# A change to a kernel

A Trainium2 kernel in raw Bass. Each change is traced through the code before it is run; then its result is given, and at the end why.

## The inputs

From the reference program:

~~~python
D_MODEL = 2048
BATCH = 1
SEQ = 128
DEPTH = 1
DEC_BATCH = 1
DEC_SEQ = 512
PAST_LEN = 128
GRID_W = 64
N_MOD = 6
EPS = 1e-6
DN_HEADS = 8
DN_DK = 128
DN_DV = 128
DN_CHUNK = 64
CONV_K = 3
QK_W = DN_HEADS * DN_DK
V_W = DN_HEADS * DN_DV
GM_GROUPS = 8
GM_CH = 128
GM_WIDTH = GM_GROUPS * GM_CH
GM_CHUNK = 128
N_IN = 2 * QK_W + 2 * V_W + 4 * DN_HEADS + 2 * GM_WIDTH + 2 * D_MODEL
PEER_HEADS = 8
PEER_NKEYS = 128
PEER_EXPERTS = PEER_NKEYS * PEER_NKEYS
PEER_DKEY = 256
PEER_TOPK = 16
PEER_TOKEN_BLOCK = 128
kernel_name = "hybrid_deltanet_gmlp_peer_diffusion_step"
_drawn_inputs = setup_inputs
def setup_inputs(seed: int = 0) -> dict:
    key = jax.random.key(seed)
    ks = jax.random.split(key, 32)
    f32 = jnp.float32
    L, D = DEPTH, D_MODEL
    nrm = lambda k, shape, scale: jax.random.normal(k, shape, f32) * scale
    dt = jnp.exp(jax.random.uniform(ks[11], (L, 2, DN_HEADS), f32, np.log(1e-3), np.log(1e-1)))
    return {
        'x_prompt': nrm(ks[0], (BATCH, SEQ, D), 1.0),
        'x_sample': nrm(ks[1], (DEC_BATCH, DEC_SEQ, D), 1.0),
        'state_delta': nrm(ks[2], (DEC_BATCH, DEPTH, 2, DN_HEADS, DN_DK, DN_DV), DN_DK ** -0.5),
        'c': nrm(ks[3], (DEC_BATCH, D), 1.0),
        'c_ctx': nrm(ks[4], (D,), 1.0),
        'w_mod': nrm(ks[5], (L, D, N_MOD * D), D ** -0.5),
        'b_mod': nrm(ks[6], (L, N_MOD * D), 0.02),
        'norm_mix': 1.0 + nrm(ks[7], (L, D), 0.02),
        'w_in': nrm(ks[8], (L, D, N_IN), D ** -0.5),
        'conv_w': nrm(ks[9], (L, CONV_K, 2 * QK_W + V_W), CONV_K ** -0.5),
        'dn_a_log': jnp.log(jax.random.uniform(ks[10], (L, 2, DN_HEADS), f32, 1.0, 16.0)),
        'dn_dt_bias': dt + jnp.log(-jnp.expm1(-dt)),
        'dn_norm': 1.0 + nrm(ks[12], (L, DN_DV), 0.02),
        'gm_norm': 1.0 + nrm(ks[13], (L, GM_WIDTH), 0.02),
        'gm_w_s': nrm(ks[14], (L, GM_GROUPS, GM_CHUNK, GM_CHUNK), GM_CHUNK ** -0.5),
        'gm_b_s': 1.0 + nrm(ks[15], (L, GM_GROUPS, GM_CHUNK), 0.02),
        'w_branch_a': nrm(ks[16], (L, V_W, D), V_W ** -0.5),
        'w_branch_b': nrm(ks[17], (L, GM_WIDTH, D), GM_WIDTH ** -0.5),
        'w_out': nrm(ks[18], (L, D, D), D ** -0.5),
        'norm_ffn': 1.0 + nrm(ks[19], (L, D), 0.02),
        'peer_w_query': nrm(ks[20], (L, D, PEER_HEADS, PEER_DKEY), D ** -0.5),
        'peer_sub_keys': nrm(ks[21], (L, PEER_HEADS, 2, PEER_NKEYS, PEER_DKEY // 2), (PEER_DKEY // 2) ** -0.5),
        'peer_u': nrm(ks[22], (L, PEER_EXPERTS, D), D ** -0.5),
        'peer_v': nrm(ks[23], (L, PEER_EXPERTS, D), PEER_HEADS ** -0.5),
        'norm_final': 1.0 + nrm(ks[24], (D,), 0.02),
    }
def setup_inputs(seed=0):
    import zlib
    import numpy as np
    out = dict(_drawn_inputs(seed))
    spreads = {}
    factors = {'dn_norm': 22.505,
     'gm_norm': 20.016,
     'gm_b_s': 22.832,
     'norm_ffn': 10.89,
     'norm_final': 8.146}
    for name, (base, spread) in spreads.items():
        noise = np.random.default_rng([zlib.crc32(name.encode()), seed]).standard_normal(out[name].shape)
        drawn = base * np.exp(spread * noise) if base else spread * noise
        out[name] = __import__('jax').numpy.asarray(drawn.astype(out[name].dtype))
    for name, factor in factors.items():
        out[name] = (out[name] * factor).astype(out[name].dtype)
    return out
~~~

## The kernel

This version passes the check below. Parts that the changes do not touch are left out, as marked.

~~~python
import math
from contextlib import ExitStack
import numpy as np
import concourse.bass as bass
from concourse import mybir
from concourse.alu_op_type import AluOpType as ALU
ACT = mybir.ActivationFunctionType
AX_X = mybir.AxisListType.X
F32 = mybir.dt.float32
I32 = mybir.dt.int32
U32 = mybir.dt.uint32
P = 128
# ... lines 13 to 23 left out
COL = 512
# ... lines 25 to 32 left out
M_FIRST = 2 * D // COL
# ... lines 34 to 195 left out
def mod_tile(pe, t, m):
    n, kq = m // 4, m % 4
    pe.wait_ge(t.mod_full[m % 3], 16 * (m // 3 + 1))
    if kq == 0:
        after(pe, t.mod_copied, n)
    modulate(pe, t.ps[:, 6, :], t, 4 * kq, t.mod_slot[m % 3], kq == 0, kq == 3).then_inc(t.mod_used, 1)
# ... lines 202 to 287 left out
                                       op0=ALU.mult, op1=ALU.add).then_inc(t.rows_used, 1)
    else:
        nc.vector.tensor_scalar(total, rows, seg.weight[:, p:p + 1], None, ALU.mult).then_inc(t.rows_used, 1)
def use_rows(dve, nc, t, rows):
    for e in rows:
        slot, full, landed = t.place[e]
        dve.wait_ge(full, landed)
        if turns(t, e):
            weigh(dve, nc, t, e)
        use_row(dve, nc, t, e, slot)
def gelu_rows(act, nc, t, rows):
    for e in rows:
        if turns(t, e):
            seg, _, _ = of_row(t, e)
            act.wait_ge(t.rows_used, e)
            nc.scalar.activation(seg.dots, seg.dots, ACT.Gelu_apprx_tanh).then_inc(t.gelu_done, 1)
def modulation(nc, t, a):
    groups = M_FIRST
    tiles = 4 * groups
    x = [t.m[:, DD:DD + D]] + [t.m[:, C + i * D:C + (i + 1) * D] for i in range(NB - 1)]
    normed = x[0:1] + [t.m[:, o:o + D] for o in (DD + D, DD + 2 * D, DD + 3 * D, E + D)]
    c, l = t.group[:2]
    turns_at = {24: range(0, 2), 25: range(2, 4), 26: range(4, 6), 27: range(6, 8), 28: range(8, 11), 29: range(11, 14),
                30: range(14, 16)}
    lat_kept, ctx_kept, input_turned = (t.sem("mo_" + n) for n in ("lat_kept", "ctx_kept", "input_turned"))
    row_enc = t.m[0:2, BG:BG + (NB - 1) * D // 2].rearrange("p (b n) -> p b n", b=NB - 1)
    which = t.m[0:2, BG + 4096:BG + 4096 + P]
    col_enc = t.m[:, BG + 5120:BG + 5120 + D // 2]
    part = [t.m[:, E + i * COL:E + (i + 1) * COL] for i in range(2)]
    bias = t.m[:, E + 1024:E + 1024 + 2 * KD]
    cond_in, pos_in, small_done, sel_step = (t.sem("mo_" + n) for n in ("cond_in", "pos_in", "small_done", "sel_step"))
    copied, turned, row_ps, row_read, rows_in = (t.sem("mo_" + n) for n in (
        "copied", "turned", "row_ps", "row_read", "rows_in"))
    x_done, sumsq, rstd, xn_done, biased = (t.sem("mo_" + n) for n in ("x_done", "sumsq", "rstd", "xn_done", "biased"))
    ss, root, inv = t.stat[:, 48:53], t.stat[:, 53:58], t.stat[:, 58:63]
    with nc.Block() as block:
        @block.sync
        def _(sp):
            sp.dma_start(t.cond[:], a["cond"]).then_inc(cond_in, 16)
            sp.dma_start(t.ident[:], a["c_ident"]).then_inc(cond_in, 16)
            for n in range(tiles):
                load_tile(sp, t, a["w_mod"], n, n)
            for n in range(4):
                load_tile(sp, t, a["w_qkv"], tiles + n, n)
        @block.scalar
        def _(act):
            act.wait_ge(cond_in, 32)
            act.wait_ge(small_done, 1)
            nc.scalar.activation(t.scond[:, :, 0:2], t.cond[:], ACT.Silu).then_inc(small_done, 1)
            act.dma_start(row_enc, a["c_row_enc"]).then_inc(pos_in, 16)
            act.dma_start(which, a["c_which"]).then_inc(pos_in, 16)
            act.dma_start(col_enc, a["c_col_enc"]).then_inc(pos_in, 16)
            for b in range(NB):
                act.dma_start(x[b], a["x"][b]).then_inc(rows_in, 16)
            act.dma_start(t.tri[:], a["c_tri"]).then_inc(t.x_in, 16)
            act.dma_start(t.small[:, 1:33], a["c_small"]).then_inc(t.x_in, 16)
            act.dma_start(t.small[:, 33:34], a["dn_norm"]).then_inc(t.x_in, 16)
            act.dma_start(t.cw[:], a["conv_w"]).then_inc(t.x_in, 16)
            act.dma_start(t.gate_const[:, 0:16], a["a_log"].partition_broadcast(P)).then_inc(t.x_in, 16)
            act.dma_start(t.gate_const[:, 16:32], a["dt_bias"].partition_broadcast(P)).then_inc(t.x_in, 16)
            act.dma_start(t.stat[:, 32:48], a["norm_mix"]).then_inc(t.x_in, 16)
            act.dma_start(bias, a["b_mod_t"]).then_inc(t.x_in, 16)
            def copy(n):
                tile_done(act, t, 4 * n + 3)
                after(act, turned, n - 1)
                nc.scalar.activation(part[n % 2], t.ps[:, n % 2, :], ACT.Copy).then_inc(copied, 1)
            for b in range(NB):
                copy(b)
                if b:
                    act.wait_ge(row_read, 2 * b)
                    act.wait_ge(x_done, b)
                else:
                    act.wait_ge(rows_in, 16 * NB)
                nc.scalar.activation(t.ps[:, 4:8, :].rearrange("p a n -> p (a n)"), x[b],
                                     ACT.Square, accum_out=ss[:, b:b + 1]).then_inc(sumsq, 1)
                act.wait_ge(sumsq, b + 1)
            act.wait_ge(rstd, 1)
            nc.scalar.activation(root, root, ACT.Sqrt).then_inc(rstd, 1)
            for n in range(NB, groups):
                copy(n)
# ... lines 368 to 374 stand in the diff
            nc.scalar.activation(t.gate_const[:, 0:16], t.gate_const[:, 0:16], ACT.Exp).then_inc(t.init, 1)
        @block.tensor
        def _(pe):
            def turn(n):
                pe.wait_ge(copied, n + 1)
                for j in range(4):
                    o = 2 * (4 * n + j)
                    mm = pe.matmul(t.ps[:, 2, o:o + 2], part[n % 2][:, j * P:(j + 1) * P], t.sel[:, 0:2],
                                   start=True, stop=True)
                mm.then_inc(turned, 1)
            def encode(i):
                if i == 0:
                    pe.wait_ge(pos_in, 48)
                else:
                    pe.wait_ge(row_read, i)
                pe.matmul(t.ps[:, 3, :], which, row_enc[:, i // 2, i % 2 * COL:(i % 2 + 1) * COL],
                          start=True, stop=True).then_inc(row_ps, 1)
            def turn_input(k):
                pe.wait_ge(xn_done, NB)
                after(pe, lat_kept, k - 1)
                after(pe, ctx_kept, k - 1)
                for b in range(NB):
                    out = t.ps[:, 4 + k % 2, (b - 1) * P:b * P] if b else t.ps[:, 6 + k % 2, 0:P]
                    mm = pe.transpose(out, normed[b][:, k * P:(k + 1) * P], t.ident[:])
                mm.then_inc(input_turned, 1)
            pe.wait_ge(small_done, 2)
            pe.wait_ge(sel_step, 3)
            for n in range(groups):
                after(pe, copied, n - 1)
                for kq in range(4):
                    tile_full(pe, t, 4 * n + kq)
                    mm = modulate(pe, t.ps[:, n % 2, :], t, 4 * kq, tile_slot(t, 4 * n + kq), kq == 0, kq == 3)
                    mm.then_inc(t.tile_done, 1)
                    if 13 <= 4 * n + kq < 21:
# ... lines 409 to 416 stand in the diff
            nc.vector.memset(t.scond[:], 0.0).then_inc(small_done, 1)
            nc.vector.memset(t.ones[:], 1.0).then_inc(t.init, 1)
            nc.vector.memset(t.eps, EPS).then_inc(t.init, 1)
            nc.vector.memset(t.q_log, -0.5 * math.log(P)).then_inc(t.init, 1)
            dve.wait_ge(cond_in, 32)
            nc.vector.tensor_tensor(t.sel[:], t.ident[:, 0:32], t.ident[:, 32:64], ALU.add).then_inc(sel_step, 1)
            for j in (2, 3):
                dve.wait_ge(sel_step, j - 1)
                nc.vector.tensor_tensor(t.sel[:], t.sel[:], t.ident[:, 32 * j:32 * j + 32], ALU.add).then_inc(sel_step, 1)
            dve.wait_ge(rows_in, 16 * NB)
            dve.wait_ge(pos_in, 48)
            for b in range(1, NB):
                for i in range(2):
                    dve.wait_ge(row_ps, 2 * b + i - 1)
                    cols = x[b][:, i * COL:(i + 1) * COL]
                    nc.vector.tensor_tensor(cols, t.ps[:, 3, :], cols, ALU.add).then_inc(row_read, 1)
                nc.vector.tensor_tensor(x[b][:, D // 2:D], x[b][:, D // 2:D], col_enc, ALU.add).then_inc(x_done, 1)
            dve.wait_ge(sumsq, NB)
            nc.vector.tensor_scalar(root, ss, 1.0 / D, EPS, ALU.mult, ALU.add).then_inc(rstd, 1)
            dve.wait_ge(rstd, 2)
            nc.vector.reciprocal(inv, root).then_inc(rstd, 1)
            dve.wait_ge(rstd, 3)
            for b in range(NB):
                nc.vector.tensor_scalar(normed[b], x[b], inv[:, b:b + 1], None, ALU.mult).then_inc(xn_done, 1)
            for k in range(KD):
                dve.wait_ge(input_turned, k + 1)
                nc.vector.tensor_copy(c.h[:, k, :], t.ps[:, 6 + k % 2, 0:P]).then_inc(ctx_kept, 1)
            dve.wait_ge(turned, groups)
            dve.wait_ge(t.x_in, 16 * 8)
            for i, out in ((0, t.shift1), (1, t.scale1)):
                nc.vector.tensor_tensor(out[:], t.ps[:, 2, 2 * KD * i:2 * KD * (i + 1)].rearrange("p (k c) -> p k c", c=2),
                                        wide(bias[:, KD * i:KD * (i + 1)], 2), ALU.add).then_inc(biased, 1)
            dve.wait_ge(biased, 2)
            nc.vector.scalar_tensor_tensor(out=t.scale1[:], in0=t.scale1[:], scalar=1.0, in1=wide(t.stat[:, 32:48], 2),
                                           op0=ALU.add, op1=ALU.mult).then_inc(t.init, 1)
        @block.gpsimd
        def _(pool):
            pool.wait_ge(row_read, 2 * (NB - 1))
            pool.wait_ge(x_done, NB - 1)
            pool.wait_ge(t.tile_done, tiles - 3)
            for m in range(3):
                mod_load(pool, t, a, m)
    t.tiles += tiles
def qkv(nc, t, a, g, block):
    nt, nb, ctx = g.nt, g.nb, g.ctx
    h, heads = g.h, g.heads
    y = [g.d(i * nt, nt) for i in range(2)]
    s = [g.d((2 + i) * nt, nt) for i in range(2)]
    sq, norm = g.d(4 * nt, nt), g.d(5 * nt, nt)
    wg = g.d(6 * nt, KD * 32).rearrange("p (k n) -> p k n", k=KD)
    gate_part = g.d(6 * nt + KD * 32, nt)
    blocks = slice(g.first, g.first + nb)
    beta, log_decay, beg, gl = (x[:, blocks, :] for x in (t.beta, t.log_decay, t.beg, t.g))
    consts_in, conv_step, psum_read, silu_done, sq_done, norm_ps, norm_step, qk_done, gates_ps, gates = (
        t.sem("qk_" + n) for n in ("consts_in", "conv_step", "psum_read", "silu_done", "sq_done", "norm_ps", "norm_step",
                                   "qk_done", "gates_ps", "gates"))
    first_staged, scaled = t.sem("qk_first_staged"), t.sem("qk_scaled")
    tiles, normed = 3 * H, 2 * H
    behind = take(t, [0] * tiles if ctx else [2] + [4, 5] * 10 + [4, 2, 0], 6)
    q, sums, raws = (18, 5, 4) if ctx else (4, 6, 7)
    raw = t.ps[:, raws, 0:32 * nb].rearrange("p (b n) -> p b n", b=nb)
    @block.sync
    def _(sp):
        sp.dma_start(wg.rearrange("p k n -> p (k n)"), a["w_gates"]).then_inc(consts_in, 16)
        sp.dma_start(g.d(4096, 2304), a["c_masks"]).then_inc(consts_in, 16)
        for n in range(4, tiles):
            load_tile(sp, t, a["w_qkv"], n, n)
        sp.wait_ge(consts_in, 32)
    @block.gpsimd
    def _(pool):
        for n in range(tiles):
            if ctx:
                mod_feed(pool, t, a, n)
            else:
                if 1 <= n <= normed:
                    pool.wait_ge(norm_step, 2 * n)
                    nc.gpsimd.tensor_tensor(heads[:, n - 1, :], s[(n - 1) % 2], norm, ALU.mult).then_inc(qk_done, 1)
                if n == 0:
                    pool.wait_ge(t.index_done, 2)
                gather_rows(pool, nc, t, a, behind, n)
# ... lines 497 to 1008 left out
def branches(nc, t, a, g, block):
# ... lines 1010 to 1065 left out
    def _(pe):
        def turn(n):
            after(pe, oT_read, n - 1)
            pe.wait_ge(o_staged, n + 1)
            for b in range(nb):
                mm = pe.transpose(t.ps[:, 4 + n % 2, b * P:(b + 1) * P], staged[n % 2][:, b], t.ident[:])
            mm.then_inc(oT_ps, 1)
# ... lines 1073 to 1084 left out
        for n in range(H):
# ... lines 1086 to 1090 left out
            turn(n)
            if ctx:
                spare(m0 + n)
        for c in range(2):
            for kq in range(4):
                tile_full(pe, t, H + 4 * c + kq)
                for b in range(nb):
                    if kq == 0 and c == 0:
                        pe.wait_ge(z_read, H)
                    if kq == 0 and c == 1:
                        pe.wait_ge(oT_read, H)
                    for kk in range(4):
                        k = 4 * kq + kk
                        mm = pe.matmul(t.ps[:, 4 * c + b, :], h[:, k, b * P:(b + 1) * P],
                                       tile_slot(t, H + 4 * c + kq)[:, kk * COL:(kk + 1) * COL],
                                       start=(k == 0), stop=(k == KD - 1))
                    if kq == 3 and b < nb - 1:
# ... lines 1108 to 1307 left out
def merge_one(nc, t, a, g, block):
# ... lines 1309 to 1319 left out
    def _(sp):
        n = 0
        for c in range(4):
            for name, tiles in weights:
                for kq in range(tiles):
                    if n >= 4:
                        load_tile(sp, t, a[name], n, tiles * c + kq)
# ... lines 1327 to 1340 left out
    def _(pe):
        def turn(c):
            pe.wait_ge(sum_done, c + 1)
            after(pe, merged_done, c - 1)
            for k in range(4):
                mm = pe.transpose(t.ps[:, 4 + c % 2, k * P:(k + 1) * P], row_part[:, k * P:(k + 1) * P], t.ident[:])
            mm.then_inc(turned, 1)
# ... lines 1348 to 1350 left out
        for c in range(4):
            for s, (x, tiles) in enumerate(((h, 4), (g.on, 2), (h, 4), (g.gm, 2))):
# ... lines 1353 to 1355 left out
                for kq in range(tiles):
                    tile_full(pe, t, n)
                    for kk in range(4):
                        k = 4 * kq + kk
# ... lines 1360 to 1363 left out
                if c and s == 0:
                    turn(c - 1)
# ... lines 1366 to 1370 left out
        turn(3)
# ... lines 1372 to 1425 left out
def output_projection(nc, t, a, g, block):
# ... lines 1427 to 1521 left out
    def _(pe):
        if last:
            pe.wait_ge(t.part_step, KD)
        def part_products(c, kq, b):
            if kq == 0 and c >= 2:
                pe.wait_ge(part_done, nb * (c - 2) + b + 1)
            for kk in range(4):
                k = 4 * kq + kk
                mm = pe.matmul(t.ps[:, 4 * (c % 2) + b, :], merged[:, k, b * P:(b + 1) * P],
                               tile_slot(t, 4 * c + kq)[:, kk * COL:(kk + 1) * COL],
# ... lines 1532 to 1534 left out
            elif kq == 3:
                mm.then_inc(bank_done, 1)
        for c in range(3 if last else 4):
            for kq in range(4):
                tile_full(pe, t, 4 * c + kq)
                if ctx and c == 0 and kq >= 2:
                    pe.wait_ge(t.merged_done, kq + 1)
                for b in range(nb):
                    part_products(c, kq, b)
        if last:
            for b in range(nb):
                for kq in range(4):
                    if b == 0:
                        tile_full(pe, t, 12 + kq)
                    part_products(3, kq, b)
# ... lines 1550 to 1900 left out
def experts(nc, t, a, block):
# ... lines 1902 to 1931 left out
    slot_of, fill, before, last_in, fills = [], [], [], [None] * 4, [0] * 4
# ... lines 1933 to 1995 left out
    def _(pe):
# ... lines 1997 to 2025 left out
        def turn(q):
            pe.wait_ge(folded, max(8, 4 * q + 4))
            after(pe, joined, 2 * (q - 1))
            for i, (low, n) in enumerate(((0, P), (P, P - SPARE))):
                for c in range(4 * q, 4 * q + 4):
                    mm = pe.transpose(t.ps[0:n, turn_banks[q % 2][i], c % 4 * P:(c % 4 + 1) * P],
                                      kept[:, c, low:low + n], t.ident[:])
            mm.then_inc(turned, 1)
# ... lines 2034 to 2047 left out
        def add_rows(h):
            n = 2 * HALF * h + HALF
            for first, w in passes[h]:
# ... lines 2051 to 2057 left out
                for s in range(HALF):
# ... lines 2059 to 2071 left out
                    if h and first == 8 and s in (16, 32):
                        turn(s // 16 - 1)
                    if h and first == 12 and s == 40:
                        turn(2)
# ... lines 2076 to 2091 left out
        turn(3)
# ... lines 2093 to 2370 left out
def row_tiles(w):
    n, kq = w.shape[1] // COL, w.shape[0] // (4 * P)
    return np.ascontiguousarray(w.reshape(kq, 4, P, n, COL).transpose(3, 0, 2, 1, 4)).reshape(kq * n, P, TILE)
# ... lines 2374 to 2446 left out
~~~

## The check

Each version is built for the chip and then run in the instruction-level simulator with its race detector on. The run must end, and the outputs must be finite and agree with the reference within bounds. A version can fail by a data race, a semaphore race, a deadlock, NaN or inf, wrong values, a read of memory that it has not written, or a refusal by the build. The simulator fills memory that was never written with NaN and refuses most reads of bytes that still belong to an earlier tile.

## Change 1, to the kernel above

~~~diff
--- before.py
+++ after.py
@@ -368,7 +368,7 @@
                 for k in range(8 * (n - NB), min(8 * (n - NB) + 8, KD)):
                     act.wait_ge(input_turned, k + 1)
                     nc.scalar.activation(l.h[:, k, :], t.ps[:, 4 + k % 2, :], ACT.Copy).then_inc(lat_kept, 1)
-                if n == groups - 2:
+                if n == groups - 1:
                     for b in range(1, NB):
                         act.dma_start(t.x_rows[b], x[b]).then_inc(t.x_spilled, 16)
             act.wait_ge(t.x_in, 16 * 8)
@@ -409,8 +409,8 @@
                         encode(4 * n + kq - 13)
                     for k in turns_at.get(4 * n + kq, ()):
                         turn_input(k)
-                if n:
-                    turn(n - 1)
+                    if n and kq == 1:
+                        turn(n - 1)
             turn(groups - 1)
         @block.vector
         def _(dve):
~~~

### Trace

1. The diff in order:
 - Hunk 1, scalar engine: the stores `act.dma_start(t.x_rows[b], x[b])` move from the pass `n == groups - 2` to `n == groups - 1`. They touch `x[1..]`, DRAM `t.x_rows`, and semaphore `t.x_spilled`.
 - Hunk 2, tensor engine: `turn(n - 1)` moves from after the four `kq` tiles of group n into the `kq` loop, after the tile with `kq == 1`. It touches PSUM bank 2, `part[(n-1) % 2]`, `copied` and `turned`. `turn(groups - 1)` stays last.

2. Constants. `D` is 2048 and `COL` 512, so `M_FIRST = 2 * D // COL` gives `groups` = 8 and `tiles` = 32. `normed` lists five operands and `ss` is `t.stat[:, 48:53]`, five columns, so `NB` = 5. `encode` covers i = 0..7, one per tile 13..20, which matches 2 * (NB - 1) = 8 additions on the vector engine.

3. Hunk 1. Is the store still issued exactly once, after the last write of `x[b]`? `for n in range(NB, groups)` runs n = 5, 6, 7, so `n == 7` is reached once. For n = 7 the range of k is from 16 to min(24, 16), empty, so only `copy(7)` lies between the old place and the new one. The `x[b]` additions end at `x_done`; ACT passes `act.wait_ge(x_done, b)` for b = 1..4 long before. The four increments of 16 on `t.x_spilled` are unchanged. It closes inside this block; the later readers of `t.x_spilled` are left out.

4. Hunk 2, memory. Could the earlier turn disturb an open accumulation? Group n accumulates in bank `n % 2`, 0 or 1, with `kq == 0` starting and `kq == 3` ending. `turn` writes `t.ps[:, 2, o:o + 2]` with `start=True`. The Trainium skill states that a first matmul clears the written bits of its own bank only, so banks 0 and 1 keep theirs. Each turn output is a single matmul on its own columns, so clearing bank 2's bits loses no data. Closed.

5. Hunk 2, buffer reuse. `copy(n)` writes `part[n % 2]` after `after(act, turned, n - 1)`, protecting the read by `turn(n - 2)`. `turn(n - 1)` waits `pe.wait_ge(copied, n + 1)` with its own argument, thus `copied >= n`. These conditions do not depend on where the turn stands. What can change is progress.

6. First trips. At n = 1, kq = 1 the PE has finished tiles 0..5 and `turn(0)` needs `copied >= 1`. `copy(0)` needs group 0's tiles only. It passes. At n = 2, kq = 1, tile 9, `turn(1)` needs `copied >= 2`. ACT does `copy(0)`, then the Square of `x[0]` after `rows_in`, then `copy(1)`, which needs group 1's tiles and no turn. It passes.

7. Trip n = 3, kq = 1, tile 13. Does `turn(2)` need something the PE issues later? The loop body at tile 13 does `modulate`, then `encode(4 * n + kq - 13)` = `encode(0)`, then, with the new lines, `turn(2)`, which waits `copied >= 3`. That third increment comes from `copy(2)`.
 - ACT's program order is `copy(1)`, then for b = 1 `act.wait_ge(row_read, 2 * b)`, which is `row_read >= 2`, then `x_done >= 1`, the Square, and only then `copy(2)`.
 - `row_read` is incremented by the vector engine: i = 0 waits `row_ps >= 1`, i = 1 waits `row_ps >= 2`.
 - `row_ps` reaches 2 only with `encode(1)`, issued at tile 14, that is n = 3, kq = 2, after `turn(2)` in the PE's stream.
 
8. The cycle: PE waits in `turn(2)` for `copied` 3; ACT waits for `row_read` 2; DVE waits for `row_ps` 2; PE holds `encode(1)` behind `turn(2)`. Values stop at `copied` 2, `row_read` 1, `row_ps` 1. Could another party raise any of them? All three semaphores are created in `modulation`, and each has one printed incrementing line: `copy`, the DVE addition, and `encode`. Nothing else breaks the loop.

9. Cross-check with the old position: `turn(2)` stood after tile 15, by when `encode(0)`, `encode(1)` and `encode(2)` were issued; `encode(2)` waits `row_read >= 2`, which DVE supplies from the first two. ACT then reached `copy(2)`. The cycle is therefore new with the change.

10. Weighing. Hunk 1 is harmless in the printed lines, and the turn's memory accesses stay ordered. The wait cycle at tile 13 involves no timing: every schedule meets it, before any output is written. The forecast is a hang.

Verdict before the run: it deadlocks (chance of passing: 2 in 100).

### Result

The version deadlocked.

~~~text
DeadlockException: Deadlock detected!
simulate(): machine quiescent with 52 timeline(s) still parked — deadlock:
  core 0 I-151: parked on SemWait { wait: SyncWait { sync_type: semaphore, id: 143, ant_name: Some("mo_row_read"), wait_mode: sem_ge_imm, wait_value: Some(2), wait_reg: None }, receive_overhead_ns: 4 }
  core 0 I-313: parked on SemWait { wait: SyncWait { sync_type: semaphore, id: 140, ant_name: Some("mo_copied"), wait_mode: sem_ge_imm, wait_value: Some(3), wait_reg: None }, receive_overhead_ns: 29 }
  core 0 I-591: parked on SemWait { wait: SyncWait { sync_type: semaphore, id: 142, ant_name: Some("mo_row_ps"), wait_mode: sem_ge_imm, wait_value: Some(2), wait_reg: None }, receive_overhead_ns: 7 }
[cut]
~~~

## Trying a fix

Steps 7 and 8 found this fault: the waits `mo_row_read` 2, `mo_copied` 3 and `mo_row_ps` 2 are ACT, PE and DVE of that cycle. `turn(2)` must follow `encode(1)`, issued at tile 14; `kq == 2` supplies that while keeping every turn inside its group.

~~~diff
--- before.py
+++ after.py
@@ -410,5 +410,5 @@
                     for k in turns_at.get(4 * n + kq, ()):
                         turn_input(k)
-                    if n and kq == 1:
+                    if n and kq == 2:
                         turn(n - 1)
             turn(groups - 1)
~~~

At tile 14, `encode(1)` precedes `turn(2)`, so `row_read` reaches 2 and `copy(2)` follows. `copy(3)` needs `row_read` 4 from `encode(3)` at tile 16, before `turn(3)` at tile 18; `copy(4)` and `copy(5)` likewise have their encodes. `copy(6)` needs eight input turns, issued by tile 27, before `turn(6)` at tile 30. The remaining risk is a left-out reader affected by the later stores of `x[b]`, which looks small. Chance of passing: 92 in 100.

The patched version passed the check.

The run confirms that the wait cycle is gone; the patched version was not run on a chip. The patch cures the fault by order of issue and keeps the turns of groups 0 to 6 inside the `kq` loop. It gives up one tile of the earlier place on all seven trips, though only n = 3 needs that. "keeping every turn inside its group" is wrong: `turn(n - 1)` stands among the tiles of group n, and `turn(groups - 1)` stays after the loop. Hunk 1 passed only together with the rest, so no run proves it alone.

## Why change 1 failed

The deciding rule comes from the code: each engine issues in program order, so a wait must not stand ahead of an instruction of its own engine that the awaited increment depends on. Before the change `turn(2)` stood after tile 15, behind `encode(0)` to `encode(2)`, and that place protected it. A chip would hang too (not run); the Trainium skill's debugging page names unsatisfiable semaphore waits as a cause of hangs.

The trace in hindsight. The forecast was right. Step 7 decided it, and step 8 closed the cycle. The stalled values in step 8 follow from the code; the message prints only the waited-for values.

Step 2 takes `D` as 2048 and infers `NB` = 5 from the operand lists, since their definitions are left out; the bodies of `after`, `tile_full` and `tile_done` are left out too, and the argument for the patch reads them by their names. The cycle needs only that `M_FIRST` exceeds 3 and `NB` exceeds 1.

Hunk 1 was judged harmless on the printed lines. The failing run stops before its stores, so it settles nothing there; the patched version passed with the hunk in place. Step 10's "before any output is written" also rests on unseen callers.

To carry over. When a wait for another engine's increment is moved earlier in an engine's stream, list the instructions of that engine that it now precedes and check whether the increment depends, through any chain of waits, on one of them. Test every trip of the loop: here only one trip closes the cycle, while the last trip is safe.
